# A change to a kernel

A Trainium2 kernel in Tile. Each change is traced through the code before it is run; then its result is given, and at the end why.

## The inputs

From the reference program:

~~~python
D_MODEL = 1024
BATCH = 1
SEQ = 512
DEPTH = 2
MEM_LEN = 256
HEAD_DIM = D_MODEL // 16
N_RET_HEADS = 8
N_ATT_HEADS = 8
RET_WIDTH = N_RET_HEADS * HEAD_DIM
ATT_WIDTH = N_ATT_HEADS * HEAD_DIM
MIX_WIDTH = RET_WIDTH + ATT_WIDTH
IN_WIDTH = 4 * RET_WIDTH + 3 * ATT_WIDTH
RET_CHUNK = 128
DILATED_PATTERNS = ((128, 1), (512, 4), (2048, 16))
ATT_BLOCK = 64
N_MEM_HEADS = 4
MEM_HEAD_DIM = D_MODEL // N_MEM_HEADS
PEER_HEADS = 8
PEER_N_KEYS = 128
PEER_N_EXPERTS = PEER_N_KEYS * PEER_N_KEYS
PEER_TOPK = 16
PEER_QUERY_DIM = 256
PEER_HALF = PEER_QUERY_DIM // 2
PEER_TOKEN_BLOCK = 128
RMS_EPS = 1e-6
NEG_INF = -1e30
kernel_name = 'hybrid_retention_dilated_peer_encoder'
_drawn_inputs = setup_inputs
def setup_inputs(seed: int = 0) -> dict:
    key = jax.random.key(seed)
    ks = jax.random.split(key, 20)
    f32 = jnp.float32
    def normal(k, shape, scale):
        return jax.random.normal(k, shape, f32) * scale
    def gain(k, shape):
        return 1.0 + 0.05 * jax.random.normal(k, shape, f32)
    base_logit = jnp.log(2.0 ** (5.0 + jnp.arange(N_RET_HEADS, dtype=f32)) - 1.0)
    return {
        'x': normal(ks[0], (BATCH, SEQ, D_MODEL), 1.0),
        'mem': normal(ks[1], (BATCH, MEM_LEN, D_MODEL), 1.0),
        'norm_mix': gain(ks[2], (DEPTH, D_MODEL)),
        'w_in': normal(ks[3], (DEPTH, D_MODEL, IN_WIDTH), D_MODEL ** -0.5),
        'ret_decay_logit': base_logit[None, None, :] + 0.1 * jax.random.normal(ks[4], (DEPTH, 2, N_RET_HEADS), f32),
        'ret_norm_gain': gain(ks[5], (DEPTH, RET_WIDTH)),
        'att_norm_gain': gain(ks[6], (DEPTH, ATT_WIDTH)),
        'w_out': normal(ks[7], (DEPTH, MIX_WIDTH, D_MODEL), MIX_WIDTH ** -0.5),
        'norm_mem': gain(ks[8], (DEPTH, D_MODEL)),
        'norm_mem_kv': gain(ks[9], (DEPTH, D_MODEL)),
        'w_mem_q': normal(ks[10], (DEPTH, D_MODEL, D_MODEL), D_MODEL ** -0.5),
        'w_mem_kv': normal(ks[11], (DEPTH, D_MODEL, 2 * D_MODEL), D_MODEL ** -0.5),
        'w_mem_o': normal(ks[12], (DEPTH, D_MODEL, D_MODEL), D_MODEL ** -0.5),
        'norm_ffn': gain(ks[13], (DEPTH, D_MODEL)),
        'peer_w_query': normal(ks[14], (DEPTH, D_MODEL, PEER_HEADS * PEER_QUERY_DIM), D_MODEL ** -0.5),
        'peer_sub_keys': normal(ks[15], (DEPTH, 2, PEER_N_KEYS, PEER_HALF), PEER_HALF ** -0.5),
        'peer_expert_down': normal(ks[16], (DEPTH, PEER_N_EXPERTS, D_MODEL), D_MODEL ** -0.5),
        'peer_expert_up': normal(ks[17], (DEPTH, PEER_N_EXPERTS, D_MODEL), (PEER_HEADS * PEER_TOPK) ** -0.5),
        'norm_final': gain(ks[18], (D_MODEL,)),
    }
def setup_inputs(seed=0):
    import zlib
    import numpy as np
    out = dict(_drawn_inputs(seed))
    spreads = {}
    factors = {'norm_mem': 8.0, 'norm_mem_kv': 5.764, 'norm_ffn': 4.888}
    for name, (base, spread) in spreads.items():
        noise = np.random.default_rng([zlib.crc32(name.encode()), seed]).standard_normal(out[name].shape)
        drawn = base * np.exp(spread * noise) if base else spread * noise
        out[name] = __import__('jax').numpy.asarray(drawn.astype(out[name].dtype))
    for name, factor in factors.items():
        out[name] = (out[name] * factor).astype(out[name].dtype)
    return out
~~~

## The kernel

This version passes the check below. Parts that the changes do not touch are left out, as marked.

~~~python
import math
from contextlib import ExitStack
import concourse.bass as bass
import concourse.tile as tile
from concourse import mybir
from concourse._compat import with_exitstack
F32 = mybir.dt.float32
F32R = mybir.dt.float32r
BF = mybir.dt.bfloat16
F16 = mybir.dt.float16
I32 = mybir.dt.int32
U32 = mybir.dt.uint32
U16 = mybir.dt.uint16
AF = mybir.ActivationFunctionType
OP = mybir.AluOpType
AX = mybir.AxisListType.X
PSUM = bass.MemoryType.PSUM
DRAM = bass.MemoryType.DRAM
D = 1024
S = 512
L = 2
NB = 4
KT = 8
MEM = 256
NK = 128
NE = NK * NK
SLOTS = 128
HD = 64
EPS = 1e-6
WREL = 896
SIZES = [16, 8, 5, 4, 3, 2, 2, 2]
NCAND = 50
GSC = 4096.0
ND = 384
TB = 16
OB = 8
GI = 8
QB = 3
CB = 10
LAG = 24
EMIT = (2,)
TCK = {"schedule_with_timeline_sim": True}
RB = 3
CA = 3
A4 = 3
B2 = 3
WR = 4
KH = 7
AH = 5
NOW = 1
FP = ((0, 1, 0), (1, 1, 1))
GA = 1
GSTEP = 2
SIDE = 262
class Kernel:
    def __init__(self, ctx, tc, a, out):
        self.ctx, self.tc, self.nc, self.a, self.out = ctx, tc, tc.nc, a, out
    def pool(self, st, name, bufs=1, space=None, side=None):
        kw = {"reuse_waits": "tile"} if space is None else {"space": space}
        if side:
            kw["side"] = side
        return st.enter_context(self.tc.tile_pool(name=name, bufs=bufs, **kw))
    def bcast_rows(self, dst, src, offset, n):
        ap = bass.AP(tensor=src.tensor, offset=src.offset + offset, ap=[[0, 128], [1, n]])
        self.nc.sync.dma_start(dst, ap)
    def rstd(self, pool, ss, n, width):
        nc = self.nc
        v = pool.tile([128, width], F32, name="rs_v", bufs=2)
        nc.vector.tensor_scalar(v, ss, 1.0 / n, EPS, op0=OP.mult, op1=OP.add)
        yi = pool.tile([128, width], I32, name="rs_y", bufs=2)
# ... lines 71 to 73 left out
        b = pool.tile([128, width], F32, name="rs_b", bufs=2)
        for _ in range(3):
# ... lines 76 to 79 left out
    def norm_rows(self, pool, xs, gain, keep=None, tag=("nr_h", 2)):
        nc = self.nc
        for i, x in enumerate(xs):
            h = (keep or {}).get(i)
            if h is None:
                h = pool.tile([128, D], F32, name=tag[0], bufs=tag[1])
            ss = pool.tile([128, 1], F32, name="nr_ss", bufs=2)
            nc.scalar.activation(h, x, AF.Square, accum_out=ss)
            r = self.rstd(pool, ss, D, 1)
            nc.vector.scalar_tensor_tensor(h, x, r, gain, op0=OP.mult, op1=OP.mult)
            yield i, h
    def split(self, hi, lo, src):
        self.nc.scalar.activation(hi, src, AF.Copy)
        self.nc.vector.tensor_sub(lo, src, hi)
    def to_T(self, h, out, col, out2=None, col2=0):
        nc = self.nc
        for g in range(2):
            pt = self.ps.tile([128, 4, 128], F32, name="t", bufs=2)
            for k in range(4):
                kk = 4 * g + k
                nc.tensor.transpose(pt[:, k, :], h[:, kk * 128:(kk + 1) * 128], self.ident)
            self.parts(out, (slice(4 * g, 4 * g + 4), slice(col, col + 128)), pt)
            if out2:
                self.parts(out2, (slice(4 * g, 4 * g + 4), slice(col2, col2 + 128)), pt)
    def parts(self, out, at, src):
        o = [t[:, at[0], at[1]] for t in out]
        if len(o) == 2:
            self.split(*o, src)
        else:
            self.nc.scalar.activation(o[0], src, AF.Copy)
    def wload(self, src):
        raw = self.wp.tile([128, D], F32, name="w_raw", bufs=WR)
        self.nc.sync.dma_start(raw if len(src.shape) == 2 else raw.rearrange("p (a b) -> p a b", a=src.shape[1]), src)
        return raw
    def wsplit(self, src, pool=None):
        raw = self.wload(src)
        hi = (pool or self.wp).tile([128, D], F32R, name="w_hi", bufs=2 if pool else 3)
        lo = (pool or self.wp).tile([128, D], F32R, name="w_lo", bufs=2 if pool else 3)
        self.split(hi, lo, raw)
        return hi, lo
    def weights(self, w, c0, full):
        for g in range(2):
            src = w[g * 512:(g + 1) * 512, c0:c0 + 256].rearrange("(k p) c -> p k c", p=128)
            parts = (self.wload(src),) if full else self.wsplit(src)
            yield [t.rearrange("p (k c) -> p k c", k=4) for t in parts]
    def proj_T(self, *args):
        for _ in self.proj_T_steps(*args):
            pass
    def proj_N(self, *args):
        for _ in self.proj_N_steps(*args):
            pass
    def proj_T_steps(self, w, c0, ncols, hT, T, evac):
        nc = self.nc
        pairs = ((0, 0), (0, 1), (1, 0)) if len(hT) == 2 else ((0, 0),)
        for u in range(ncols // 256):
            wt = list(self.weights(w, c0 + u * 256, len(hT) == 1))
            for s in range(2):
                ps = self.ps.tile([128, 512], F32, name="pj", bufs=2)
# ... lines 138 to 143 left out
    def proj_N_steps(self, w, c0, ncols, hT, blocks, evac):
        nc = self.nc
        pairs = ((0, 0), (0, 1), (1, 0)) if len(hT) == 2 else ((0, 0),)
        for u in range(ncols // 256):
            wt = list(self.weights(w, c0 + u * 256, len(hT) == 1))
            for i in range(blocks):
                ps = self.ps.tile([128, 512], F32, name="pj", bufs=2)
# ... lines 151 to 157 left out
    def setup(self):
# ... lines 159 to 162 left out
        self.ps = self.pool(self.ctx, "psum", space=PSUM)
        self.ident = c.tile([128, 128], F32, name="ident")
        self.iota_r = c.tile([128, NK, OB], F16, name="iota_r")
        self.iota_c = c.tile([128, NCAND, 16], F16, name="iota_c")
        with ExitStack() as st:
            t = self.pool(st, "setup", side="right")
            jp = t.tile([128, 128], I32, name="jp", bufs=2)
            nc.gpsimd.iota(jp, pattern=[[1, 128]], base=0, channel_multiplier=-1)
            nc.vector.tensor_scalar(self.ident, jp, 0.0, None, op0=OP.is_equal)
            jp = t.tile([128, 128], I32, name="jp", bufs=2)
            nc.gpsimd.iota(jp, pattern=[[1, 128]], base=0, channel_multiplier=0)
            iota = t.tile([128, 128], F32, name="iota")
# ... lines 175 to 178 left out
        for b in range(NB):
            t = self.xpool.tile([128, D], F32, name=f"x{b}")
            nc.sync.dma_start(t, a["x"][0, b * 128:(b + 1) * 128, :])
            self.x.append(t)
    def log_gamma(self, pool, l):
        nc = self.nc
        z = pool.tile([128, 16], F32, name="lg_z")
        self.bcast_rows(z, self.a["ret_decay_logit"], l * 16, 16)
        n = pool.tile([128, 16], F32, name="lg_n")
        nc.vector.tensor_scalar(n, z, -1.0, None, op0=OP.mult)
        nc.vector.tensor_tensor(n, z, n, op=OP.min)
        e = pool.tile([128, 16], F32, name="lg_e")
        nc.scalar.activation(e, n, AF.Exp)
        s = pool.tile([128, 16], F32, name="lg_s")
# ... lines 193 to 195 left out
        s2 = pool.tile([128, 16], F32, name="lg_s2")
        nc.vector.tensor_mul(s2, s, s)
        p = pool.tile([128, 16], F32, name="lg_p")
# ... lines 199 to 203 left out
        lg = pool.tile([128, 16], F32, name="lg")
        nc.vector.scalar_tensor_tensor(lg, z, 0.0, p, op0=OP.min, op1=OP.add)
        return lg
    def q_stack(self, sb, p, scale):
        nc = self.nc
        q = sb.tile([128, 2, S], F32R, name="Q", bufs=QB)
        lo = sb.tile([128, S], F32R, name="qlo", bufs=2)
        for j in range(2):
            r = slice(64 * j, 64 * j + 64)
            nc.scalar.activation(q[r, j, :], p[r, :], AF.Copy, scale=scale)
            nc.vector.scalar_tensor_tensor(lo[r, :], p[r, :], scale, q[r, j, :], op0=OP.mult, op1=OP.subtract)
            o = slice(64 - 64 * j, 128 - 64 * j)
            nc.scalar.dma_start(q[o, j, :].bitcast(F32), lo[r, :].bitcast(F32))
        return q
    def k_stack(self, sb, p, scale):
        nc = self.nc
        hi = sb.tile([128, 2, S], F32R, name="K1", bufs=QB)
        lo = sb.tile([128, 2, S], F32R, name="K2", bufs=QB)
        for j in range(2):
            r = slice(64 * j, 64 * j + 64)
            o = slice(64 - 64 * j, 128 - 64 * j)
            nc.scalar.activation(hi[r, j, :], p[r, :], AF.Copy, scale=scale)
            nc.scalar.dma_start(hi[o, j, :].bitcast(F32), hi[r, j, :].bitcast(F32))
            nc.vector.scalar_tensor_tensor(lo[r, j, :], p[r, :], scale, hi[r, j, :], op0=OP.mult, op1=OP.subtract)
            nc.scalar.dma_start(lo[o, j, :].bitcast(F32), lo[r, j, :].bitcast(F32))
        return hi, lo
    def heads(self, sb, w, cq, ck, hT, sq, sk):
        for u in range(2):
            qs, ks = [], []
            self.proj_T(w, cq + u * 256, 256, hT, S, lambda ct, p: qs.append(self.q_stack(sb, p, sq)))
            self.proj_T(w, ck + u * 256, 256, hT, S, lambda ct, p: ks.append(self.k_stack(sb, p, sk)))
            for c in range(2):
                for j in range(2):
                    yield 4 * u + 2 * c + j, qs[c][:, j, :], [k[:, j, :] for k in ks[c]]
    def norm_heads(self, sb, cat, gain, g, silu=None):
# ... lines 239 to 241 left out
        sq = sb.tile([128, NB, 256], F32, name="nr_h", bufs=2)
        nc.scalar.activation(sq, v, AF.Square)
        ss = sb.tile([128, 16], F32, name="hss", bufs=2)
# ... lines 245 to 251 left out
    def mix(self, l, kvp):
        nc, a, ps = self.nc, self.a, self.ps
        with ExitStack() as st:
# ... lines 255 to 258 left out
            relp = ea.tile([128, WREL], F16, name="relp")
            nc.sync.dma_start(relp, a["relpos"])
            reln = ea.tile([128, WREL], F16, name="reln")
            nc.sync.dma_start(reln, a["relneg"])
            gain = sb.tile([128, D], F32, name="gain")
            self.bcast_rows(gain, a["norm_mix"], l * D, D)
            hT = (sb.tile([128, KT, S], F32R, name="T_hi"), sb.tile([128, KT, S], F32R, name="T_lo"))
# ... lines 266 to 268 left out
            def N_out(c0, silu=False):
                t = ea.tile([128, NB, 512], F32, name="rv", bufs=2)
                def evac(i, c, p):
                    o = t[:, i, c:c + 256]
                    if silu:
                        nc.scalar.activation(o, p, AF.Exp, scale=-1.0)
                        nc.vector.tensor_scalar(o, o, 1.0, None, op0=OP.add)
                        nc.vector.reciprocal(o, o)
                        nc.vector.tensor_mul(o, p, o)
                    else:
                        nc.scalar.activation(o, p, AF.Copy)
# ... lines 280 to 282 left out
            cat = sb.tile([128, NB, D], F32, name="cat")
            for h, q, ks in self.heads(ea, w, 0, 512, hT, 1.0, HD ** -0.5):
                dm = ea.tile([128, WREL], F32, name="dm", bufs=2)
# ... lines 286 to 289 left out
                for kb in range(NB):
                    s = ps.tile([128, 512], F32, name="s", bufs=2)
                    for i in range(2):
                        nc.tensor.matmul(s, ks[i][:, kb * 128:(kb + 1) * 128], q, start=(i == 0), stop=(i == 1))
                    pt = ea.tile([128, 512], F32, name="pt", bufs=5)
# ... lines 295 to 297 left out
                po = ps.tile([128, NB, HD], F32, name="og"[h % 2])
# ... lines 299 to 303 left out
            gcat = sb.tile([128, D], F32, name="gain")
# ... lines 305 to 310 left out
            den = sb.tile([128, 8, NB], F32, name="den")
            rden = sb.tile([128, 8, NB], F32, name="rden")
            for h, q, ks in self.heads(ea, w, 2048, 2560, hT, HD ** -0.5, 1.0):
                if h == KH:
                    kT = self.mem_norm(l, sb)
                bias = ea.tile([128, WREL], F32, name="dm", bufs=2)
                nc.sync.dma_start(bias, a["att_bias"][h])
                po = ps.tile([128, NB, HD], F32, name="og"[h % 2])
                for qb in range(NB):
                    s = ps.tile([128, 512], F32, name="s", bufs=2)
                    for i in range(2):
                        nc.tensor.matmul(s, q[:, qb * 128:(qb + 1) * 128], ks[i], start=(i == 0), stop=(i == 1))
                    p = ea.tile([128, 512], F32, name="p", bufs=3)
                    m = ea.tile([128, 2], F32, name="m", bufs=4)
# ... lines 325 to 328 left out
                    tp = ps.tile([128, 4, 128], F32, name="t", bufs=2)
                    for kb in range(NB):
                        nc.tensor.transpose(tp[:, kb, :], p[:, kb * 128:(kb + 1) * 128], self.ident)
                    pt = ea.tile([128, 4, 128], F32, name="pt", bufs=5)
# ... lines 333 to 349 left out
            cT = (cp.tile([128, KT, S], F32R, name="C_hi"), cp.tile([128, KT, S], F32R, name="C_lo"))
            for k in range(KT):
                pt = ps.tile([128, NB, 128], F32, name="t", bufs=2)
# ... lines 353 to 355 left out
            def ev_x(i, c, p):
                nc.vector.tensor_add(self.x[i][:, c:c + 256], p, self.x[i][:, c:c + 256])
# ... lines 358 to 361 left out
    def mem_norm(self, l, sb):
        nc, a = self.nc, self.a
        kT = sb.tile([128, KT, S], F32R, name="T_hi")
        kT = (kT[:, :, :MEM], kT[:, :, MEM:])
        t = sb.tile([128, 4, D], F32, name="T_lo")
        self.bcast_rows(t[:, 3, :], a["norm_mem_kv"], l * D, D)
        for i in range(2):
            x = t[:, i, :]
            nc.sync.dma_start(x, a["mem"][0, i * 128:(i + 1) * 128, :])
            ss = sb.tile([128, 1], F32, name="nr_ss", bufs=2)
# ... lines 372 to 376 left out
    def mem_kv(self, l, lp, hT):
        nc, a = self.nc, self.a
        self.mk = lp.tile([128, KT, MEM], F32, name="mk")
        self.mv = lp.tile([128, 2, D], F32, name="mv")
        def ev_k(ct, p):
            nc.scalar.activation(self.mk[:, ct, :], p, AF.Copy, scale=256 ** -0.5)
        self.proj_T(a["w_mem_kv"][l], 0, D, hT, MEM, ev_k)
        yield
        def ev_v(i, c, p):
            nc.scalar.activation(self.mv[:, i, c:c + 256], p, AF.Copy)
        self.proj_N(a["w_mem_kv"][l], D, D, hT, 2, ev_v)
    def tail(self, l, pair, sb, gp, lp):
        nc, a, ps = self.nc, self.a, self.ps
        xs = self.x[2 * pair:2 * pair + 2]
        gain = sb.tile([128, D], F32, name="a4", bufs=A4)
        self.bcast_rows(gain, a["norm_mem"], l * D, D)
        def operand(full, name):
            if full:
                return sb.tile([128, KT, 256], F32, name=name),
            return sb.tile([128, KT, 256], F32R, name="P_hi"), sb.tile([128, KT, 256], F32R, name="P_lo")
        hT = operand(FP[pair][0], "P_lo")
# ... lines 398 to 400 left out
        qT = gp.tile([128, KT, 256], F32, name="mq", bufs=2)
        def ev_q(ct, p):
            nc.scalar.activation(qT[:, ct, :], p, AF.Copy)
        yield from self.proj_T_steps(a["w_mem_q"][l], 0, D, hT, 256, ev_q)
        oT = operand(FP[pair][1], "P_hi")
        for hh in range(2):
            pT = sb.tile([128, 2, 2, 256], F32, name="a4", bufs=A4)
            for b in range(2):
                s = ps.tile([128, 2, 256], F32, name="s", bufs=2)
# ... lines 410 to 414 left out
                m = sb.tile([128, 8], F32, name="mm", bufs=4)
                nc.vector.reduce_max(m[:, 0:2], s, axis=AX)
                nc.vector.tensor_scalar(m[:, 2:4], m[:, 0:2], -1.0, None, op0=OP.mult)
                p = sb.tile([128, 2, 256], F32, name="b2", bufs=B2)
# ... lines 419 to 424 left out
                tp = ps.tile([128, 4, 128], F32, name="t", bufs=2)
# ... lines 426 to 429 left out
            for j in range(2):
                hd = 2 * hh + j
                po = ps.tile([128, 2, 256], F32, name="o", bufs=1)
# ... lines 433 to 439 left out
        def ev_x(i, c, p):
            nc.vector.tensor_add(xs[i][:, c:c + 256], p, xs[i][:, c:c + 256])
        yield from self.proj_N_steps(a["w_mem_o"][l], 0, D, oT, 2, ev_x)
        gain = sb.tile([128, D], F32, name="a4", bufs=A4)
        self.bcast_rows(gain, a["norm_ffn"], l * D, D)
        d = 2 * pair * 128
        inner = d + 256 <= ND
        hT = [t[:, :, d:d + 256] for t in self.hT] if inner else operand(FP[pair][2], "P_lo")
        keep = {}
        for i in range(2):
            b = 2 * pair + i
            if b * 128 >= ND:
                keep[i] = self.hn[b] = lp.tile([128, D], F32, name=f"hn{b}")
        for i, h in self.norm_rows(sb, xs, gain, keep, ("a4", A4)):
            b = 2 * pair + i
            self.to_T(h, hT, i * 128, self.hT if b * 128 < ND and not inner else None, b * 128)
        yield
        R = [Route(self, l, 2 * pair + i, gp, lp) for i in range(2)]
        self.routes += R
        q2 = {}
        def ev_p(ct, p):
            hd, c = divmod(ct, 2)
            if c == 0:
                q2[0] = sb.tile([128, 2, 256], F32, name="b2", bufs=B2)
# ... lines 464 to 466 left out
            for i in range(2):
                sc = ps.tile([128, 2, 128], F32, name="s", bufs=2)
# ... lines 469 to 471 left out
                wk = sb.tile([128, 2, 128], F32, name="b2", bufs=B2)
# ... lines 473 to 475 left out
    def top16(self, v, idx, src, wk):
        nc = self.nc
        nc.vector.max(v[:, 0:8], src)
        nc.vector.max_index(idx[:, 0:8], v[:, 0:8], src)
        nc.vector.match_replace(wk, v[:, 0:8], src, -3e38)
        nc.vector.max(v[:, 8:16], wk)
        nc.vector.max_index(idx[:, 8:16], v[:, 8:16], wk)
    def sparse(self, b, r, gp, lp):
        nc, a = self.nc, self.a
        ei = r.ei
        act = lp.tile([128, SLOTS], F32, name=f"act{b}")
        c = lp.tile([128, SLOTS], F32, name=f"cf{b}")
        def gather(tab, j):
            t = gp.tile([128, D], F32, name="row", bufs=RB)
            nc.gpsimd.indirect_dma_start(out=t, out_offset=None, in_=tab,
                                         in_offset=bass.IndirectOffsetOnAxis(ap=ei[:, j:j + 1], axis=0))
            return t
        for j in range(SLOTS):
            t = gather(a["expert_down"], j)
            nc.vector.scalar_tensor_tensor(t, t, 1.0, self.hn[b], op0=OP.mult, op1=OP.mult, accum_out=act[:, j:j + 1])
            yield
        nc.scalar.activation(c, act, AF.Gelu_apprx_tanh)
        nc.vector.tensor_mul(c, c, r.g)
        for j in range(SLOTS):
            t = gather(a["expert_up"], j)
            nc.vector.scalar_tensor_tensor(self.x[b], t, c[:, j:j + 1], self.x[b], op0=OP.mult, op1=OP.add)
            yield
    def dense(self, l, sb, ap, gates, late_pool, side):
        nc, a, ps = self.nc, self.a, self.ps
        nb = ND // 128
        banks = ["s", "s", "t", "t", "o", "g", "pj", "pj"]
        acc = [[ps.tile([128, 512], F32, name=banks[2 * b + h], bufs=banks.count(banks[2 * b + h])) for h in range(2)]
               for b in range(2)]
        spare = banks[2 * nb:]
        hi, lo = self.hT
        gview = self.Gd.rearrange("n p i t -> p n i t")
        started = set()
        def load_gates(pool, i1, b0, b1, name, bufs):
            n = 128 // TB
            gt = pool.tile([128, (b1 - b0) * n, GI, TB], F32, name=name, bufs=bufs)
            nc.sync.dma_start(gt, gview[:, b0 * n:b1 * n, i1:i1 + GI, :])
            return gt
        def down(i1):
            dh, dl = (t.rearrange("p (k e) -> p k e", k=KT) for t in self.wsplit(a["down_T"][l, i1]))
            bank = spare[i1 % len(spare)]
            pa = ps.tile([128, 512], F32, name=bank, bufs=banks.count(bank))
            for k in range(KT):
                nc.tensor.matmul(pa[:, :ND], dh[:, k, :], hi[:, k, :], start=(k == 0), stop=False)
                nc.tensor.matmul(pa[:, :ND], dh[:, k, :], lo[:, k, :], start=False, stop=False)
                nc.tensor.matmul(pa[:, :ND], dl[:, k, :], hi[:, k, :], start=False, stop=(k == KT - 1))
            return pa
        def gelu(pool, pa, b0, b1, name, bufs):
            c = pool.tile([128, (b1 - b0) * 128], F32, name=name, bufs=bufs)
            nc.scalar.activation(c, pa[:, b0 * 128:b1 * 128], AF.Gelu_apprx_tanh)
            return c
        def gated(c, gt, i1):
            nc.vector.tensor_mul(c.rearrange("p (n t) -> p n t", t=TB), c.rearrange("p (n t) -> p n t", t=TB),
                                 gt[:, :, i1 % GI, :])
            ch = sb.tile([128, ND], F32R, name="ch", bufs=2)
            cl = sb.tile([128, ND], F32R, name="cl", bufs=2)
            n = c.shape[1]
            self.split(ch[:, :n], cl[:, :n], c)
            return ch, cl
        def up_table(i1):
            return self.wsplit(a["expert_up"][l * NE + i1 * NK:l * NE + (i1 + 1) * NK, :], pool=sb)
        def up(cc, uu, b0, b1, last):
            for b in range(b0, b1):
                s = slice((b - b0) * 128, (b - b0 + 1) * 128)
                for x, y in ((0, 0), (0, 1), (1, 0)):
                    for h in range(2):
                        nc.tensor.matmul(acc[b][h], cc[x][:, s], uu[y][:, h * 512:(h + 1) * 512],
                                         start=(b, h) not in started, stop=last and x == 1)
                        started.add((b, h))
        late, owed = {}, 0.0
        for i1 in range(LAG):
            if i1 % GI == 0:
                ga = load_gates(sb, i1, 0, NOW, "gta", GA)
            pa = down(i1)
            c = gelu(ap, pa, 0, NOW, "ca", CA)
            late[i1] = gelu(ap if i1 < AH else sb, pa, NOW, nb, "cb", AH if i1 < AH else LAG - AH)
            uu = up_table(i1)
            up(gated(c, ga, i1), uu, 0, NOW, False)
            take(gates, GSTEP)
        take(gates, 1000)
        lt, rest = late_pool()
        side = side(lt)
        acc.append([ps.tile([128, 512], F32, name=banks[2 * nb - 2 + h], bufs=banks.count(banks[2 * nb - 2 + h]))
                    for h in range(2)])
        gt = None
        for i1 in range(LAG, NK):
            if i1 % GI == 0:
                gt = load_gates(lt, i1, 0, nb, "gt", 2)
            pa = down(i1)
            c = gelu(lt, pa, 0, nb, "c", 3)
            uu = up_table(i1)
            up(gated(c, gt, i1), uu, 0, nb, i1 == NK - 1)
            n = i1 - LAG - 4
            if 0 <= n < LAG:
                if n % GI == 0:
                    gb = load_gates(lt, n, NOW, nb, "gtb", 1)
                uu = up_table(n)
                up(gated(late[n], gb, n), uu, NOW, nb, False)
            owed += SIDE / (NK - LAG)
            take(side, int(owed))
            owed -= int(owed)
        take(side, 1000)
        for b in range(nb):
            xb = self.x[b]
            for h in range(2):
                nc.vector.tensor_add(xb[:, h * 512:(h + 1) * 512], acc[b][h], xb[:, h * 512:(h + 1) * 512])
    def layer(self, l):
        nc, a = self.nc, self.a
        with ExitStack() as lst:
            st = lst.enter_context(ExitStack())
            self.mix(l, st)
            lp = self.pool(lst, "layer", side="right")
            dp = self.pool(lst, "gdram", space=DRAM)
            self.hn, self.routes = {}, []
            self.Gd = dp.tile([ND // TB, 128, NK, TB], F32, name="Gd")
            self.hT = (lp.tile([128, KT, ND], F32R, name="hT_hi"), lp.tile([128, KT, ND], F32R, name="hT_lo"))
            self.keysT = lp.tile([128, 2, NK], F32, name="keysT")
            nc.sync.dma_start(self.keysT, a["keys_T"][l].rearrange("c d k -> d c k"))
            ap = self.pool(lst, "ahead", side="right")
            gst = lst.enter_context(ExitStack())
            gp = self.pool(gst, "gates", side="right")
            with st:
                sb = self.pool(st, "tail")
                t0, t1 = (self.tail(l, pair, sb, gp, lp) for pair in range(2))
                for t, n in ((t0, 11), (t1, 1), (t0, 1), (t1, 4), (t0, 1000)):
                    take(t, n)
                side = chain(*[r.choose() for r in self.routes[:NOW]])
                for n, _ in enumerate(t1):
                    take(side, EMIT[n] if n < len(EMIT) else EMIT[-1])
                take(side, 1000)
            gates = chain(*[r.choose() for r in self.routes[NOW:] if r.b * 128 < ND])
            def late_pool():
                gst.close()
                return self.pool(lst, "dense2"), 0
            def sparse(sb):
                for r in self.routes:
                    if r.b * 128 >= ND:
                        r.sb = sb
                        yield from r.half(0)
                        yield from r.half(1)
                        r.rows(lp)
                        yield from self.sparse(r.b, r, sb, lp)
            self.dense(l, self.pool(lst, "dense"), ap, gates, late_pool, sparse)
    def final(self):
        nc, a = self.nc, self.a
        with ExitStack() as st:
            sb = self.pool(st, "fin")
            gain = sb.tile([128, D], F32, name="gain")
            self.bcast_rows(gain, a["norm_final"], 0, D)
            for b, h in self.norm_rows(sb, self.x, gain):
                nc.sync.dma_start(self.out[0, b * 128:(b + 1) * 128, :], h)
class Route:
    def __init__(self, k, l, b, sb, lp):
        self.k, self.l, self.b, self.sb = k, l, b, sb
        i = b % 2
        if b * 128 >= ND:
            i, sb = b, lp
        self.sv = sb.tile([128, 8, 2, 16], F32, name=f"sv{i}")
        self.si = sb.tile([128, 8, 2, 16], U32, name=f"si{i}")
        self.ef = sb.tile([128, SLOTS], F32, name=f"ef{i}")
        self.g = lp.tile([128, SLOTS], F32, name=f"g{b}")
    def half(self, hf):
        nc, sb = self.k.nc, self.sb
        hs = slice(4 * hf, 4 * hf + 4)
        sv, si = self.sv[:, hs], self.si[:, hs]
        sif = sb.tile([128, 4, 2, 16], F32, name="sif", bufs=2)
        nc.vector.tensor_copy(sif, si)
        cand = sb.tile([128, 4, NCAND], F32, name="cand")
        cande = sb.tile([128, 4, NCAND], F32, name="cande")
        o = 0
        for r, n in enumerate(SIZES):
            nc.vector.tensor_add(cand[:, :, o:o + n], sv[:, :, 0, r:r + 1].to_broadcast([128, 4, n]), sv[:, :, 1, 0:n])
            nc.vector.scalar_tensor_tensor(cande[:, :, o:o + n], sif[:, :, 0, r:r + 1].to_broadcast([128, 4, n]),
                                           float(NK), sif[:, :, 1, 0:n], op0=OP.mult, op1=OP.add)
            o += n
        nc.vector.tensor_add(cand[:, :, o:o + 8], sv[:, :, 0, 8:16], sv[:, :, 1, 0:1].to_broadcast([128, 4, 8]))
        nc.vector.scalar_tensor_tensor(cande[:, :, o:o + 8], sif[:, :, 0, 8:16], float(NK),
                                       sif[:, :, 1, 0:1].to_broadcast([128, 4, 8]), op0=OP.mult, op1=OP.add)
        best = sb.tile([128, 4, 16], F32, name="best", bufs=2)
        pos = sb.tile([128, 4, 16], U32, name="pos", bufs=2)
        for h in range(4):
            wk = sb.tile([128, NCAND], F32, name="wkc")
            self.k.top16(best[:, h, :], pos[:, h, :], cand[:, h, :], wk)
        posf = sb.tile([128, 4, 16], F16, name="posf", bufs=2)
        nc.vector.tensor_copy(posf, pos)
        for h in range(0, 4, 2):
            wide = sb.tile([128, 2, NCAND, 16], U16, name="wide")
            nc.scalar.activation(wide, cande[:, h:h + 2, :, None].to_broadcast([128, 2, NCAND, 16]), AF.Copy)
            pick = sb.tile([128, 2, NCAND, 16], U16, name="pick")
            nc.vector.tensor_tensor(pick, self.k.iota_c[:, None].to_broadcast([128, 2, NCAND, 16]),
                                    posf[:, h:h + 2, None, :].to_broadcast([128, 2, NCAND, 16]), op=OP.is_equal)
            nc.vector.tensor_mul(pick, pick, wide)
            n = NCAND
            while n > 2:
                m = n // 2
                nc.vector.tensor_add(pick[:, :, 0:m], pick[:, :, 0:m], pick[:, :, n - m:n])
                n -= m
            yield
            o = (4 * hf + h) * 16
            nc.vector.tensor_add(self.ef[:, o:o + 32].rearrange("p (h j) -> p h j", j=16), pick[:, :, 0], pick[:, :, 1])
        gd = sb.tile([128, 4, 16], F32, name="gd", bufs=2)
        nc.vector.tensor_sub(gd, best, best[:, :, 0:1].to_broadcast([128, 4, 16]))
        nc.scalar.activation(gd, gd, AF.Exp)
        gs = sb.tile([128, 4], F32, name="gs", bufs=2)
        nc.vector.reduce_sum(gs, gd, axis=AX)
        nc.vector.reciprocal(gs, gs)
        nc.vector.tensor_mul(self.g[:, hf * 64:hf * 64 + 64].rearrange("p (h k) -> p h k", k=16), gd,
                             gs[:, :, None].to_broadcast([128, 4, 16]))
    def choose(self):
        yield from self.half(0)
        yield from self.half(1)
        yield from self.gates()
    def rows(self, lp):
        self.ei = lp.tile([128, SLOTS], I32, name=f"ei{self.b}")
        self.k.nc.vector.tensor_scalar(self.ei, self.ef, float(self.l * NE), None, op0=OP.add)
    def gates(self):
        k, nc, sb, ps = self.k, self.k.nc, self.sb, self.k.ps
        tp = ps.tile([128, 4, 128], F32, name="o", bufs=1)
        nc.tensor.transpose(tp[:, 0, :], self.ef, k.ident)
        nc.tensor.transpose(tp[:, 1, :], self.g, k.ident)
        ei = sb.tile([128, SLOTS], I32, name="gi_e")
        nc.vector.tensor_copy(ei, tp[:, 0, :])
        ii = sb.tile([128, 3, SLOTS], I32, name="gi_i")
# ... lines 703 to 705 left out
        iT = sb.tile([128, 3, 128], F16, name="gi_T")
        nc.vector.tensor_copy(iT, ii)
        gg = sb.tile([128, 2, 128], F16, name="gi_g")
        nc.scalar.activation(gg[:, 0, :], tp[:, 1, :], AF.Copy, scale=GSC)
        nc.vector.scalar_tensor_tensor(gg[:, 1, :], tp[:, 1, :], GSC, gg[:, 0, :], op0=OP.mult, op1=OP.subtract)
        def same(j, n, name):
            t = sb.tile([128, n, 128], F16, name=name)
            v = [128, n, 128 // OB, OB]
            nc.vector.tensor_tensor(t.rearrange("p n (a b) -> p n a b", b=OB),
                                    k.iota_r[:, 0:n, None, :].to_broadcast(v),
                                    iT[:, j, None, :].rearrange("p n (a b) -> p n a b", b=OB).to_broadcast(v),
                                    op=OP.is_equal)
            return t
        low, high = same(1, 16, "gi_v"), [None, same(2, 8, "gi_u")]
        high[0] = sb.tile([128, 8, 128], F16, name="gi_w")
# ... lines 721 to 723 left out
        for tb in range(128 // TB):
            stage = sb.tile([128, NK, TB], F32, name="mq", bufs=2)
            for ob in range(TB // OB):
                ts = slice(tb * TB + ob * OB, tb * TB + ob * OB + OB)
                oh = [sb.tile([128, NK, OB], F16, name=f"oh{j}", bufs=2) for j in range(3)]
# ... lines 729 to 734 left out
                for q in range(OB // 4):
                    pg = ps.tile([128, 4, 128], F32, name="go"[q % 2], bufs=1)
# ... lines 737 to 744 left out
            yield
def take(it, n):
    for _ in range(n):
        if next(it, it) is it:
            return
def chain(*its):
    for it in its:
        yield from it
@with_exitstack
def peer_encoder(ctx, tc, a, out):
    k = Kernel(ctx, tc, a, out)
    k.setup()
    for l in range(L):
        k.layer(l)
    k.final()
def _constants(np):
    p = np.arange(128)[:, None]
    rel = np.arange(WREL)[None, :] - 384 - p
    d = np.abs(rel)
    count = (d <= 64).astype(np.float64)
    count += (d % 4 == 0) & (d <= 256)
    count += (d % 16 == 0)
    logc = np.where(count > 0, np.log(np.maximum(count, 1.0)), -1e30)
    slopes = 2.0 ** -(np.arange(8) + 1.0)
    bias = np.where(count[None] > 0, logc[None] - slopes[:, None, None] * d[None], -1e30)
    return {"relpos": np.maximum(rel, 0).astype(np.float16), "relneg": np.maximum(-rel, 0).astype(np.float16),
            "att_bias": bias.astype(np.float32)}
def _arrays(np, inputs):
    t = {k: np.ascontiguousarray(v) for k, v in inputs.items()}
    down, up, keys = t.pop("peer_expert_down"), t.pop("peer_expert_up"), t.pop("peer_sub_keys")
    t["keys_T"] = np.ascontiguousarray(keys.transpose(0, 1, 3, 2))
    t["expert_down"] = down.reshape(L * NE, D)
    t["expert_up"] = up.reshape(L * NE, D)
    t["down_T"] = np.ascontiguousarray(down.reshape(L, NK, NK, KT, 128).transpose(0, 1, 4, 3, 2))
    t.update(_constants(np))
    return t
def kernel(**inputs):
# ... lines 782 to 786 left out
    aps = {k: nc.dram_tensor(f"in_{k}", v.shape, mybir.dt.from_np(v.dtype), kind="ExternalInput").ap()
           for k, v in arrays.items()}
    out = nc.dram_tensor("out_0", (1, S, D), F32, kind="ExternalOutput").ap()
# ... lines 790 to 794 left out
~~~

## The check

Each version is built for the chip and then run in the instruction-level simulator with its race detector on. The run must end, and the outputs must be finite and agree with the reference within bounds. A version can fail by a data race, a semaphore race, a deadlock, NaN or inf, wrong values, a read of memory that it has not written, or a refusal by the build. The simulator fills memory that was never written with NaN and refuses most reads of bytes that still belong to an earlier tile. Tile gives a tile its slot at its first write; tiles of one tag take their slots in the order in which the code first writes them, while other ready work may be reordered; a deadlock over slots is found when the kernel is built.

## Change 1, to the kernel above

~~~diff
--- before.py
+++ after.py
@@ -37,11 +37,14 @@
 GI = 8
 QB = 3
 CB = 10
-LAG = 24
+LAG = 16
 EMIT = (2,)
 TCK = {"schedule_with_timeline_sim": True}
 RB = 3
 CA = 3
+ORDER = "0" * 11 + "10" + "1111" + "0" * 8 + "1" * 7
+DP = (1,) * 8
+BANKS = ("s", "s"), ("t", "t"), ("o", "g")
 A4 = 3
 B2 = 3
 WR = 4
@@ -385,8 +388,9 @@
         def ev_v(i, c, p):
             nc.scalar.activation(self.mv[:, i, c:c + 256], p, AF.Copy)
         self.proj_N(a["w_mem_kv"][l], D, D, hT, 2, ev_v)
-    def tail(self, l, pair, sb, gp, lp):
+    def tail(self, l, pair, pools, gp, lp):
         nc, a, ps = self.nc, self.a, self.ps
+        sb = pools["tail"]
         xs = self.x[2 * pair:2 * pair + 2]
         gain = sb.tile([128, D], F32, name="a4", bufs=A4)
         self.bcast_rows(gain, a["norm_mem"], l * D, D)
@@ -444,7 +448,10 @@
         self.bcast_rows(gain, a["norm_ffn"], l * D, D)
         d = 2 * pair * 128
         inner = d + 256 <= ND
-        hT = [t[:, :, d:d + 256] for t in self.hT] if inner else operand(FP[pair][2], "P_lo")
+        if inner:
+            hT = [t[:, :, d:d + 256] for t in self.hT]
+        else:
+            hT = pools["hq"].tile([128, KT, 256], F32, name="hq"),
         keep = {}
         for i in range(2):
             b = 2 * pair + i
@@ -454,6 +461,7 @@
             b = 2 * pair + i
             self.to_T(h, hT, i * 128, self.hT if b * 128 < ND and not inner else None, b * 128)
         yield
+        sb = pools["tail"]
         R = [Route(self, l, 2 * pair + i, gp, lp) for i in range(2)]
         self.routes += R
         q2 = {}
@@ -500,89 +508,6 @@
             t = gather(a["expert_up"], j)
             nc.vector.scalar_tensor_tensor(self.x[b], t, c[:, j:j + 1], self.x[b], op0=OP.mult, op1=OP.add)
             yield
-    def dense(self, l, sb, ap, gates, late_pool, side):
-        nc, a, ps = self.nc, self.a, self.ps
-        nb = ND // 128
-        banks = ["s", "s", "t", "t", "o", "g", "pj", "pj"]
-        acc = [[ps.tile([128, 512], F32, name=banks[2 * b + h], bufs=banks.count(banks[2 * b + h])) for h in range(2)]
-               for b in range(2)]
-        spare = banks[2 * nb:]
-        hi, lo = self.hT
-        gview = self.Gd.rearrange("n p i t -> p n i t")
-        started = set()
-        def load_gates(pool, i1, b0, b1, name, bufs):
-            n = 128 // TB
-            gt = pool.tile([128, (b1 - b0) * n, GI, TB], F32, name=name, bufs=bufs)
-            nc.sync.dma_start(gt, gview[:, b0 * n:b1 * n, i1:i1 + GI, :])
-            return gt
-        def down(i1):
-            dh, dl = (t.rearrange("p (k e) -> p k e", k=KT) for t in self.wsplit(a["down_T"][l, i1]))
-            bank = spare[i1 % len(spare)]
-            pa = ps.tile([128, 512], F32, name=bank, bufs=banks.count(bank))
-            for k in range(KT):
-                nc.tensor.matmul(pa[:, :ND], dh[:, k, :], hi[:, k, :], start=(k == 0), stop=False)
-                nc.tensor.matmul(pa[:, :ND], dh[:, k, :], lo[:, k, :], start=False, stop=False)
-                nc.tensor.matmul(pa[:, :ND], dl[:, k, :], hi[:, k, :], start=False, stop=(k == KT - 1))
-            return pa
-        def gelu(pool, pa, b0, b1, name, bufs):
-            c = pool.tile([128, (b1 - b0) * 128], F32, name=name, bufs=bufs)
-            nc.scalar.activation(c, pa[:, b0 * 128:b1 * 128], AF.Gelu_apprx_tanh)
-            return c
-        def gated(c, gt, i1):
-            nc.vector.tensor_mul(c.rearrange("p (n t) -> p n t", t=TB), c.rearrange("p (n t) -> p n t", t=TB),
-                                 gt[:, :, i1 % GI, :])
-            ch = sb.tile([128, ND], F32R, name="ch", bufs=2)
-            cl = sb.tile([128, ND], F32R, name="cl", bufs=2)
-            n = c.shape[1]
-            self.split(ch[:, :n], cl[:, :n], c)
-            return ch, cl
-        def up_table(i1):
-            return self.wsplit(a["expert_up"][l * NE + i1 * NK:l * NE + (i1 + 1) * NK, :], pool=sb)
-        def up(cc, uu, b0, b1, last):
-            for b in range(b0, b1):
-                s = slice((b - b0) * 128, (b - b0 + 1) * 128)
-                for x, y in ((0, 0), (0, 1), (1, 0)):
-                    for h in range(2):
-                        nc.tensor.matmul(acc[b][h], cc[x][:, s], uu[y][:, h * 512:(h + 1) * 512],
-                                         start=(b, h) not in started, stop=last and x == 1)
-                        started.add((b, h))
-        late, owed = {}, 0.0
-        for i1 in range(LAG):
-            if i1 % GI == 0:
-                ga = load_gates(sb, i1, 0, NOW, "gta", GA)
-            pa = down(i1)
-            c = gelu(ap, pa, 0, NOW, "ca", CA)
-            late[i1] = gelu(ap if i1 < AH else sb, pa, NOW, nb, "cb", AH if i1 < AH else LAG - AH)
-            uu = up_table(i1)
-            up(gated(c, ga, i1), uu, 0, NOW, False)
-            take(gates, GSTEP)
-        take(gates, 1000)
-        lt, rest = late_pool()
-        side = side(lt)
-        acc.append([ps.tile([128, 512], F32, name=banks[2 * nb - 2 + h], bufs=banks.count(banks[2 * nb - 2 + h]))
-                    for h in range(2)])
-        gt = None
-        for i1 in range(LAG, NK):
-            if i1 % GI == 0:
-                gt = load_gates(lt, i1, 0, nb, "gt", 2)
-            pa = down(i1)
-            c = gelu(lt, pa, 0, nb, "c", 3)
-            uu = up_table(i1)
-            up(gated(c, gt, i1), uu, 0, nb, i1 == NK - 1)
-            n = i1 - LAG - 4
-            if 0 <= n < LAG:
-                if n % GI == 0:
-                    gb = load_gates(lt, n, NOW, nb, "gtb", 1)
-                uu = up_table(n)
-                up(gated(late[n], gb, n), uu, NOW, nb, False)
-            owed += SIDE / (NK - LAG)
-            take(side, int(owed))
-            owed -= int(owed)
-        take(side, 1000)
-        for b in range(nb):
-            xb = self.x[b]
-            for h in range(2):
-                nc.vector.tensor_add(xb[:, h * 512:(h + 1) * 512], acc[b][h], xb[:, h * 512:(h + 1) * 512])
     def layer(self, l):
         nc, a = self.nc, self.a
         with ExitStack() as lst:
@@ -595,31 +520,36 @@
             self.hT = (lp.tile([128, KT, ND], F32R, name="hT_hi"), lp.tile([128, KT, ND], F32R, name="hT_lo"))
             self.keysT = lp.tile([128, 2, NK], F32, name="keysT")
             nc.sync.dma_start(self.keysT, a["keys_T"][l].rearrange("c d k -> d c k"))
-            ap = self.pool(lst, "ahead", side="right")
             gst = lst.enter_context(ExitStack())
+            hq = self.pool(gst, "hq", side="right")
             gp = self.pool(gst, "gates", side="right")
-            with st:
-                sb = self.pool(st, "tail")
-                t0, t1 = (self.tail(l, pair, sb, gp, lp) for pair in range(2))
-                for t, n in ((t0, 11), (t1, 1), (t0, 1), (t1, 4), (t0, 1000)):
-                    take(t, n)
-                side = chain(*[r.choose() for r in self.routes[:NOW]])
-                for n, _ in enumerate(t1):
-                    take(side, EMIT[n] if n < len(EMIT) else EMIT[-1])
-                take(side, 1000)
+            pools = {"tail": self.pool(st, "tail"), "hq": hq}
+            t0, t1 = (self.tail(l, pair, pools, gp, lp) for pair in range(2))
+            for t in ORDER:
+                take((t0, t1)[int(t)], 1)
+            st.close()
+            pools["tail"] = self.pool(lst, "peer")
+            dense = Dense(self, l, self.pool(lst, "dense"))
+            side = chain(*[r.choose() for r in self.routes[:NOW]])
+            for n in range(8):
+                take(t1, 1)
+                dense.ahead(DP[n])
+                take(side, EMIT[n] if n < len(EMIT) else EMIT[-1])
+            take(t1, 1000)
+            take(side, 1000)
             gates = chain(*[r.choose() for r in self.routes[NOW:] if r.b * 128 < ND])
-            def late_pool():
-                gst.close()
-                return self.pool(lst, "dense2"), 0
-            def sparse(sb):
+            dense.first(gates)
+            gst.close()
+            late = self.pool(lst, "late")
+            def sparse():
                 for r in self.routes:
                     if r.b * 128 >= ND:
-                        r.sb = sb
+                        r.sb = late
                         yield from r.half(0)
                         yield from r.half(1)
                         r.rows(lp)
-                        yield from self.sparse(r.b, r, sb, lp)
-            self.dense(l, self.pool(lst, "dense"), ap, gates, late_pool, sparse)
+                        yield from self.sparse(r.b, r, late, lp)
+            dense.rest(late, sparse())
     def final(self):
         nc, a = self.nc, self.a
         with ExitStack() as st:
@@ -628,6 +558,92 @@
             self.bcast_rows(gain, a["norm_final"], 0, D)
             for b, h in self.norm_rows(sb, self.x, gain):
                 nc.sync.dma_start(self.out[0, b * 128:(b + 1) * 128, :], h)
+class Dense:
+    def __init__(self, k, l, sb):
+        self.k, self.l, self.sb = k, l, sb
+        self.nb = ND // 128
+        self.gview = k.Gd.rearrange("n p i t -> p n i t")
+        self.acc, self.started = {}, set()
+        self.ca, self.cb = {}, {}
+        self.n = 0
+    def bank(self, b):
+        for h in range(2):
+            self.acc[b, h] = self.k.ps.tile([128, 512], F32, name=BANKS[b][h], bufs=BANKS[b].count(BANKS[b][h]))
+    def load_gates(self, pool, i1, b0, b1, name, bufs):
+        n = 128 // TB
+        gt = pool.tile([128, (b1 - b0) * n, GI, TB], F32, name=name, bufs=bufs)
+        self.k.nc.sync.dma_start(gt, self.gview[:, b0 * n:b1 * n, i1:i1 + GI, :])
+        return gt
+    def down(self, i1):
+        k = self.k
+        dh, dl = (t.rearrange("p (k e) -> p k e", k=KT) for t in k.wsplit(k.a["down_T"][self.l, i1]))
+        hi, lo = k.hT
+        pa = k.ps.tile([128, 512], F32, name="pj", bufs=2)
+        for kk in range(KT):
+            for x, y in ((dh, hi), (dh, lo), (dl, hi)):
+                k.nc.tensor.matmul(pa[:, :ND], x[:, kk, :], y[:, kk, :], start=(kk == 0 and x is dh and y is hi),
+                                   stop=(kk == KT - 1 and x is dl))
+        return pa
+    def gelu(self, pool, pa, b0, b1, name, bufs):
+        c = pool.tile([128, (b1 - b0) * 128], F32, name=name, bufs=bufs)
+        self.k.nc.scalar.activation(c, pa[:, b0 * 128:b1 * 128], AF.Gelu_apprx_tanh)
+        return c
+    def gated(self, c, gt, i1):
+        v = c.rearrange("p (n t) -> p n t", t=TB)
+        self.k.nc.vector.tensor_mul(v, v, gt[:, :, i1 % GI, :])
+        n = c.shape[1]
+        ch = self.sb.tile([128, ND], F32R, name="ch", bufs=2)
+        cl = self.sb.tile([128, ND], F32R, name="cl", bufs=2)
+        self.k.split(ch[:, :n], cl[:, :n], c)
+        return ch, cl
+    def up(self, c, gt, i1, b0, b1, last=False):
+        k = self.k
+        r = self.l * NE + i1 * NK
+        uu = k.wsplit(k.a["expert_up"][r:r + NK, :], pool=self.sb)
+        cc = self.gated(c, gt, i1)
+        for b in range(b0, b1):
+            s = slice((b - b0) * 128, (b - b0 + 1) * 128)
+            for x, y in ((0, 0), (0, 1), (1, 0)):
+                for h in range(2):
+                    k.nc.tensor.matmul(self.acc[b, h], cc[x][:, s], uu[y][:, h * 512:(h + 1) * 512],
+                                       start=(b, h) not in self.started, stop=last and x == 1)
+                    self.started.add((b, h))
+    def ahead(self, n):
+        for i1 in range(self.n, min(self.n + n, LAG)):
+            pa = self.down(i1)
+            self.ca[i1] = self.gelu(self.sb, pa, 0, NOW, "ca", CA)
+            self.cb[i1] = self.gelu(self.sb, pa, NOW, self.nb, "cb", LAG)
+            self.n = i1 + 1
+    def first(self, gates):
+        for b in range(2):
+            self.bank(b)
+        for i1 in range(LAG):
+            if i1 % GI == 0:
+                ga = self.load_gates(self.sb, i1, 0, NOW, "gta", GA)
+            self.ahead(i1 + 1 + CA - 2 - self.n)
+            self.up(self.ca.pop(i1), ga, i1, 0, NOW)
+            take(gates, GSTEP)
+        take(gates, 1000)
+    def rest(self, sb, side):
+        k = self.k
+        self.bank(2)
+        owed = 0.0
+        for i1 in range(LAG, NK):
+            if i1 % GI == 0:
+                gt = self.load_gates(sb, i1, 0, self.nb, "gt", 2)
+            self.up(self.gelu(sb, self.down(i1), 0, self.nb, "c", 3), gt, i1, 0, self.nb, i1 == NK - 1)
+            n = i1 - LAG - 4
+            if 0 <= n < LAG:
+                if n % GI == 0:
+                    gb = self.load_gates(sb, n, NOW, self.nb, "gtb", 1)
+                self.up(self.cb.pop(n), gb, n, NOW, self.nb)
+            owed += SIDE / (NK - LAG)
+            take(side, int(owed))
+            owed -= int(owed)
+        take(side, 1000)
+        for (b, h), t in self.acc.items():
+            x = k.x[b][:, h * 512:(h + 1) * 512]
+            k.nc.vector.tensor_add(x, t, x)
 class Route:
     def __init__(self, k, l, b, sb, lp):
         self.k, self.l, self.b, self.sb = k, l, b, sb
@@ -642,7 +658,7 @@
         nc, sb = self.k.nc, self.sb
         hs = slice(4 * hf, 4 * hf + 4)
         sv, si = self.sv[:, hs], self.si[:, hs]
-        sif = sb.tile([128, 4, 2, 16], F32, name="sif", bufs=2)
+        sif = sb.tile([128, 4, 2, 16], F32, name="sif")
         nc.vector.tensor_copy(sif, si)
         cand = sb.tile([128, 4, NCAND], F32, name="cand")
         cande = sb.tile([128, 4, NCAND], F32, name="cande")
@@ -655,12 +671,12 @@
         nc.vector.tensor_add(cand[:, :, o:o + 8], sv[:, :, 0, 8:16], sv[:, :, 1, 0:1].to_broadcast([128, 4, 8]))
         nc.vector.scalar_tensor_tensor(cande[:, :, o:o + 8], sif[:, :, 0, 8:16], float(NK),
                                        sif[:, :, 1, 0:1].to_broadcast([128, 4, 8]), op0=OP.mult, op1=OP.add)
-        best = sb.tile([128, 4, 16], F32, name="best", bufs=2)
-        pos = sb.tile([128, 4, 16], U32, name="pos", bufs=2)
+        best = sb.tile([128, 4, 16], F32, name="best")
+        pos = sb.tile([128, 4, 16], U32, name="pos")
         for h in range(4):
             wk = sb.tile([128, NCAND], F32, name="wkc")
             self.k.top16(best[:, h, :], pos[:, h, :], cand[:, h, :], wk)
-        posf = sb.tile([128, 4, 16], F16, name="posf", bufs=2)
+        posf = sb.tile([128, 4, 16], F16, name="posf")
         nc.vector.tensor_copy(posf, pos)
         for h in range(0, 4, 2):
             wide = sb.tile([128, 2, NCAND, 16], U16, name="wide")
@@ -677,7 +693,7 @@
             yield
             o = (4 * hf + h) * 16
             nc.vector.tensor_add(self.ef[:, o:o + 32].rearrange("p (h j) -> p h j", j=16), pick[:, :, 0], pick[:, :, 1])
-        gd = sb.tile([128, 4, 16], F32, name="gd", bufs=2)
+        gd = sb.tile([128, 4, 16], F32, name="gd")
         nc.vector.tensor_sub(gd, best, best[:, :, 0:1].to_broadcast([128, 4, 16]))
         nc.scalar.activation(gd, gd, AF.Exp)
         gs = sb.tile([128, 4], F32, name="gs", bufs=2)
~~~

### Trace

1. The hunks, in order.
- Constants: `LAG` 24 to 16; new `ORDER`, `DP` (eight ones), `BANKS`. `CA` stays 3.
- `tail` signature: takes `pools` and reads `sb = pools["tail"]` at its start.
- `tail`, ffn operand: the non-inner pair writes `hT` into a new F32 tile "hq" [128, 8, 256] in pool "hq" instead of "P_lo".
- `tail`, after the yield: `sb` is read again from `pools["tail"]`.
- `dense` is removed, with its tags "ca" (pool "ahead"), "cb", "gta", "gt", "gtb", "c", "ch", "cl" and the PSUM tags s, t, o, g, pj.
- `layer`: pool "ahead" goes; pools "hq", "peer", "late" come; the tails follow `ORDER`; `st.close()` comes before the last part of `t1`; `dense.ahead(DP[n])` runs eight times.
- `Dense`: the same work as methods `ahead`, `first`, `rest`; "ca" (bufs `CA`) and "cb" (bufs `LAG`) both live in pool "dense".
- `Route.half`: "sif", "best", "pos", "posf", "gd" lose `bufs=2` and take the pool's single slot.

2. `ORDER` against the old sequence. The old one was t0 11, t1 1, t0 1, t1 4, t0 to its end. The new string repeats the first four runs, then gives t0 eight steps and t1 seven: t0 gets 11 + 1 + 8 = 20 steps and t1 gets 1 + 4 + 7 = 12. If each tail has 12 steps up to the yield after the ffn norm and 8 steps of query projection (2048 columns / 256), t0 gets all its yields and t1 stops at that yield. The yields of `proj_T_steps`, `proj_N_steps` and the rest of `tail` are left out, so the count cannot be confirmed.

3. Tag "ca": who writes and who reads? The write is `self.ca[i1] = self.gelu(self.sb, pa, 0, NOW, "ca", CA)`, an activation on ScalarE into a [128, 128] tile with 3 slots. The only reader is `self.up(self.ca.pop(i1), ga, i1, 0, NOW)` in `first`, through `gated`: `tensor_mul(v, v, gt[...])` on VectorE, then `split`, which holds `scalar.activation(hi, src, AF.Copy)` and `vector.tensor_sub(lo, src, hi)`. A slot comes free only after all three.

4. The loop `for n in range(8)` by hand. Each trip calls `ahead(1)`, whose range is `range(self.n, min(self.n + 1, 16))`.
- n = 0: ca[0], slot 1 of 3.
- n = 1: ca[1], slot 2.
- n = 2: ca[2], slot 3.
- n = 3: ca[3], no slot; it needs the release of ca[0], ca[1] or ca[2].
- n = 7: ca[7]; `self.n` is 8.
No `up` call lies inside this loop. Eight tiles are written in code order before the first reader is traced. In `first`, `ahead(i1 + 1 + CA - 2 - self.n)` is `ahead(2 - 8)` at i1 = 0, an empty range, and stays empty up to i1 = 6; at i1 = 7 it adds ca[8]. That formula keeps two tiles live when `self.n` starts at 0, which fits 3 slots; the eight early calls are not bounded by it. The old loop read each "ca" in the trip that wrote it.

5. Is that only a stall, given that Tile may move ready work forward? Then `up(0)` must be able to run before the write of ca[3]. Its needs: ca[0], `ga`, a "w_raw" slot for the up table, and `acc[0, h]` on tag "s". The "w_raw" tag decides first. `wload` always takes `self.wp.tile(name="w_raw", bufs=WR)`, and tiles of one tag are first written in code order. So the raw tile of `up(0)` comes after the raw tiles of `down(0)` to `down(7)`, with 4 slots. In `up`, `gated` itself does not read `uu`, so the release of ca[0] does not need that table; the chain has to be tested through `ga` instead.

6. What `gated(ca[0])` needs: `ga`, loaded from `Gd` by `load_gates(self.sb, 0, 0, 1, "gta", 1)`. `Gd` for block 0 is filled by `routes[0].gates()`, which is the `side` chain, traced in steps of 2 between the trips; the store lines are left out. Route 0 depends on t0's scores only, and its PSUM tags are "o" and "g". Its `stage` tag "mq" follows t1's `qT`, which was written before `st.close()`. On the printed lines `ga` can arrive without ca[3]. So `gated(ca[0])` can run: "ch" and "cl" have 2 slots each. ca[0] and ca[1] can be released that way.

7. How far does that go? "ch"/"cl" tiles are released by the matmuls `matmul(self.acc[b, h], cc[x][:, s], uu[y]...)`. Those need `uu` of `up(0)`, hence raw tiles of `down(0..7)` written first, and `acc[0, 0]`, `acc[0, 1]` on tag "s", which follow in code order every `sc` tile (tag "s") that t1's `ev_p` makes through trip 7. Count: with ca[0] and ca[1] released through the two "ch" slots, ca[3] and ca[4] get slots. ca[2] can take its `tensor_mul` but not its `split`, since ch[2] needs ch[0] or ch[1] free. ca[2], ca[3], ca[4] now hold all three slots, and ca[5] has none.

8. Does the block of ca[5] reach tag "s"? `pa` of `down(5)` is a "pj" tile, 2 slots, read by the gelu into ca[5]; it keeps its slot. t1's trip-6 projection tiles ("pj", two per 256-column unit in `proj_T_steps`) pass one by one through the other slot. `pa` of `down(6)` then takes that slot and waits for ca[6]. t1's trip-7 "pj" tiles follow in code order and find both slots held. Without them `ev_p` cannot fill the last `sc` tiles. `acc[0, h]` comes after those on tag "s", so the matmuls of `up(0)` cannot start, ch[0] stays held, ca[2] stays held, ca[5] gets no slot. The ring is: ca[5] needs ch[2], ch[2] needs acc on "s", acc needs trip-7 `sc`, `sc` needs a "pj" slot, "pj" needs ca[5] or ca[6]. It leans on t1 still projecting in trip 7 (step 2); a shift of one step early would put the last projection between `down(5)` and `down(6)` and loosen this ring, which the hidden yields leave as a small doubt. The value 7 + 8 in the new code points to the aligned count.

9. Remaining places.
- "cb": 16 tiles, 16 slots, read in `rest` at n = 0 to 15 (i1 = 20 to 35); `gtb` loads at n = 0 and 8. Fine.
- "hq": written by `to_T` through `parts` with one part, F32 as `FP[1][2] = 1` gave before; pool lives in `gst`, past `st.close()`.
- `start` in `down`: true only for kk = 0 with (dh, hi); `stop` at kk = 7 with dl. Same group as before.
- `bank(2)` on "o", "g" comes after `take(gates, 1000)`.
- Single slots in `half`: "best" is last read by `tensor_sub(gd, best, ...)` within the same call, and calls are chained one after another.
- Space: "hq" adds 8 KiB, "cb" is 16 KiB in "dense" while "gates" is open; the total is not formed here, so a refusal for space stays possible.

10. Weighing. The slot ring of steps 7 and 8 follows from eight "ca" writes against three slots and holds on any schedule once t1 projects in trip 7. It would be found at build. A refusal for space could come earlier but is not shown by the printed lines. The forecast is a deadlock over the "ca" slots.

Verdict before the run: it deadlocks (chance of passing: 7 in 100).

### Result

The version deadlocked.

~~~text
DeadlockException: Deadlock detected!
Tile gta_7885 (needed by I-7886, InstDMACopy from kernel.py::575) is waiting for a slot of tag 'gta' (without tag= or offset=, a tile's tag is its name) of pool 'dense' (bufs=1); all of that tag's slots are held by gta_6962.
Tile ch_7155 (needed by I-7157, InstActivation from kernel.py::95) is waiting for a slot of tag 'ch' (without tag= or offset=, a tile's tag is its name) of pool 'dense' (bufs=2); all of that tag's slots are held by ch_6971, ch_7059.
Tile ca_6616 (needed by I-6617, InstActivation from kernel.py::589) is waiting for a slot of tag 'ca' (without tag= or offset=, a tile's tag is its name) of pool 'dense' (bufs=3); all of that tag's slots are held by ca_6053, ca_6224, ca_6420.
Tile pj_6874 (needed by I-6875, InstMatmult from kernel.py::143) is waiting for a slot of tag 'pj' (without tag= or offset=, a tile's tag is its name) of pool 'psum' (bufs=2); all of that tag's slots are held by pj_6591, pj_6787.
Tile w_hi_7150 (needed by I-7152, InstActivation from kernel.py::95) is waiting for a slot of tag 'w_hi' (without tag= or offset=, a tile's tag is its name) of pool 'dense' (bufs=2); all of that tag's slots are held by w_hi_6966, w_hi_7054.
Tile w_raw_7373 (needed by I-7374, InstDMACopy from kernel.py::115) is waiting for a slot of tag 'w_raw' (without tag= or offset=, a tile's tag is its name) of pool 'wts' (bufs=4); all of that tag's slots are held by w_raw_6870, w_raw_6872, w_raw_7148, w_raw_7248.
If the tiles on a line above must be live at the same time, raise bufs= for their tag or give some of them another tag.
  line 806, in kernel: with tile.TileContext(nc, **TCK) as tc:
~~~

## Trying a fix

Steps 4, 7 and 8 found this ring: ca_6616 is ca[5], ca_6053, ca_6224 and ca_6420 are ca[2] to ca[4], ch_7155 is `up(2)`, pj_6874 is t1's trip 7. Early writes must stop at `CA`; bounding `DP` needs no more SBUF.

~~~diff
--- before.py
+++ after.py
@@ -44,5 +44,5 @@
 CA = 3
 ORDER = "0" * 11 + "10" + "1111" + "0" * 8 + "1" * 7
-DP = (1,) * 8
+DP = (1,) * CA + (0,) * (8 - CA)
 BANKS = ("s", "s"), ("t", "t"), ("o", "g")
 A4 = 3
~~~

Three early calls write ca[0] to ca[2] into three slots. In `first`, ca[3] is added at i1 = 2, after `up(0)` and `up(1)` are traced, and two tiles stay live from there. Trips 3 to 7 then leave "pj" to t1, so "s" comes free for `acc`. No tile is added, so space does not grow. The remaining risk is a race, wrong values or a later slot wait that the deadlock hid, in the left-out lines or in `rest`. Chance of passing: 84 in 100.

The patched version passed the check.

The run confirms that three early "ca" tiles remove the deadlock; the patched version was not run on a chip. It cures the fault but gives up five of the eight early calls. "Early writes must stop at `CA`" is too strong: ca[3] and ca[4] did get slots, and ca[5] was the first refused. `ahead` still checks only `LAG`, so another `DP` could bring the fault back.

## Why change 1 failed

Tiles of one tag that must be live together need as many `bufs` as their number, and a blocked write becomes a deadlock when every slot of its tag waits for a reader that lies behind it on other tags. The rule comes from Tile's slots, which are held until the last use of a tile. The old `dense` loop read each "ca" in the trip that wrote it, so `CA = 3` was enough there.

On a chip. The build stops while the instructions are being ordered, so no program exists and nothing reaches a chip.

The trace in hindsight. Steps 4, 7 and 8 decided the case, and the ch, ca and pj lines of the message match them. Step 5 is false in saying that the "w_raw" tag decides first, and too strict in saying that `up(0)` must run before the write of ca[3]: the `gated` part was enough, since ca[3] got its slot while ch_6971 of `up(0)` was still held. The end of the same step turns away from both.

Step 2 rested on left-out yields. The message has a projection tile of t1 waiting behind two held "pj" tiles, which indicates that t1 still projects after `down(6)` and settles the doubt of step 8. Step 6 rested on unseen `Gd` stores; two "ch" tiles hold slots, so `ga` was no block for ca[0] and ca[1]. The "w_hi" holders in pool "dense" suggest that the up tables also loaded, so the raw-tile order of steps 5 and 7 was not the block.

Step 9 left a refusal for space open. None came, and the patched version, which adds no tile, passed.

To carry over. When a change hoists the writes of a tagged tile ahead of its readers, count the tiles written before the first reader against `bufs`. If there are more, follow the reader's needs through the shared tags ("pj", "s", "ch") to see whether one lies behind the blocked write.
